# A change to a kernel

A Trainium2 kernel in Tile. Each change is traced through the code before it is run; then its result is given, and at the end why.

## The inputs

From the reference program:

~~~python
D_MODEL = 2048
BATCH = 1
SEQ = 512
DEPTH = 1
CHUNK = 64
Q_BLOCK = 128
HEAD_DIM = 64
N_HEADS_DIFF = D_MODEL // (4 * HEAD_DIM)
N_HEADS_SB = D_MODEL // (4 * HEAD_DIM)
N_HEADS_CH = D_MODEL // (4 * HEAD_DIM)
DIFF_WIDTH = N_HEADS_DIFF * 2 * HEAD_DIM
SB_WIDTH = N_HEADS_SB * HEAD_DIM
CH_WIDTH = N_HEADS_CH * HEAD_DIM
MIX_WIDTH = DIFF_WIDTH + SB_WIDTH + CH_WIDTH
QKV_WIDTH = 3 * MIX_WIDTH
LEFT_CHUNKS = 8
BAND = (LEFT_CHUNKS + 1) * CHUNK
MAX_REL = 128
N_REL = (CHUNK - 1) + MAX_REL + 1
D_FF = 5632
CONV_WIDTH = 3
NORM_EPS = 1e-6
SUBLN_EPS = 1e-5
kernel_name = 'hybrid_chunk_causal_diff_sb_band_encoder'
_drawn_inputs = setup_inputs
def setup_inputs(seed: int = 0) -> dict:
    key = jax.random.key(seed)
    ks = jax.random.split(key, 20)
    def nrm(k, shape, scale):
        return jax.random.normal(k, shape, jnp.float32) * scale
    def gain(k, shape):
        return 1.0 + nrm(k, shape, 0.05)
    return {
        'x': nrm(ks[0], (BATCH, SEQ, D_MODEL), 1.0),
        'attn_norm': gain(ks[1], (DEPTH, D_MODEL)),
        'w_qkv': nrm(ks[2], (DEPTH, D_MODEL, QKV_WIDTH), D_MODEL ** -0.5),
        'lambda_q1': nrm(ks[3], (DEPTH, HEAD_DIM), 0.1),
        'lambda_k1': nrm(ks[4], (DEPTH, HEAD_DIM), 0.1),
        'lambda_q2': nrm(ks[5], (DEPTH, HEAD_DIM), 0.1),
        'lambda_k2': nrm(ks[6], (DEPTH, HEAD_DIM), 0.1),
        'diff_subln': gain(ks[7], (DEPTH, 2 * HEAD_DIM)),
        'sb_norm': gain(ks[8], (DEPTH, N_HEADS_SB, HEAD_DIM)),
        'rel_bias': nrm(ks[9], (DEPTH, N_HEADS_CH, N_REL), 0.2),
        'ch_norm': gain(ks[10], (DEPTH, N_HEADS_CH, HEAD_DIM)),
        'w_o': nrm(ks[11], (DEPTH, MIX_WIDTH, D_MODEL), MIX_WIDTH ** -0.5),
        'ffn_norm': gain(ks[12], (DEPTH, D_MODEL)),
        'w_gate': nrm(ks[13], (DEPTH, D_MODEL, D_FF), D_MODEL ** -0.5),
        'w_up': nrm(ks[14], (DEPTH, D_MODEL, D_FF), D_MODEL ** -0.5),
        'conv_w': nrm(ks[15], (DEPTH, CONV_WIDTH, D_FF), CONV_WIDTH ** -0.5),
        'conv_b': nrm(ks[16], (DEPTH, D_FF), 0.02),
        'w_down': nrm(ks[17], (DEPTH, D_FF, D_MODEL), D_FF ** -0.5),
        'final_norm': gain(ks[18], (D_MODEL,)),
    }
def setup_inputs(seed=0):
    import zlib
    import numpy as np
    out = dict(_drawn_inputs(seed))
    spreads = {}
    factors = {'lambda_q1': 4.379,
     'lambda_k1': 3.175,
     'lambda_q2': 64.0,
     'sb_norm': 2.939,
     'ch_norm': 2.73,
     'conv_b': 6.856,
     'diff_subln': 4.242,
     'ffn_norm': 3.115}
    for name, (base, spread) in spreads.items():
        noise = np.random.default_rng([zlib.crc32(name.encode()), seed]).standard_normal(out[name].shape)
        drawn = base * np.exp(spread * noise) if base else spread * noise
        out[name] = jnp.asarray(drawn.astype(out[name].dtype))
    for name, factor in factors.items():
        out[name] = (out[name] * factor).astype(out[name].dtype)
    return out
~~~

## The kernel

This version passes the check below. Parts that the changes do not touch are left out, as marked.

~~~python
from contextlib import ExitStack
import concourse.bass as bass
import concourse.tile as tile
from concourse import mybir
from concourse.masks import make_identity
from concourse._compat import with_exitstack
F32 = mybir.dt.float32
F32R = mybir.dt.float32r
AF = mybir.ActivationFunctionType
ALU = mybir.AluOpType
PSUM = bass.MemoryType.PSUM
DRAM = bass.MemoryType.DRAM
P = 128
S = 512
D = 2048
KT = D // P
NB = S // P
HD = 64
NFT = 44
CH = 4
NCH = NFT // CH
NSEV = 32
NEG = -3.0e38
SB_WAIT = 28
NORM_EPS = 1e-6
SUBLN_EPS = 1e-5
LAM_INIT = 0.2
WID = [512, 384, 256, 128]
OFF = [128, 640, 1024, 0]
TRI = 1280
PAD = 128
C_AN, C_FN, C_LN, C_CB, C_CW, C_SUB, C_SB, C_CH, C_END = 0, 16, 32, 48, 92, 224, 225, 229, 233
@with_exitstack
def trunk(ctx, tc, xT, wqkv, wo, wo15, wgu, wd, par, lam4, rel, out):
    nc = tc.nc
    sync, act, dve, pool, pe = nc.sync, nc.scalar, nc.vector, nc.gpsimd, nc.tensor
    ctx.enter_context(tc.manual_schedule(engines={mybir.EngineType.PE}))
    const = ctx.enter_context(tc.tile_pool(name="const", bufs=1))
    wraw = ctx.enter_context(tc.tile_pool(name="wraw", bufs=2))
    wspl = ctx.enter_context(tc.tile_pool(name="wspl", bufs=3))
    big = ctx.enter_context(tc.tile_pool(name="big", bufs=1))
    dram = ctx.enter_context(tc.tile_pool(name="dram", bufs=1, space=DRAM))
    ps_acc = ctx.enter_context(tc.tile_pool(name="ps_acc", bufs=4, space=PSUM))
    ps_att = ctx.enter_context(tc.tile_pool(name="ps_att", bufs=4, space=PSUM))
    def split(hi, lo, src):
        act.copy(out=hi, in_=src)
        dve.tensor_tensor(out=lo, in0=src, in1=hi.bitcast(F32), op=ALU.subtract)
    def mm3(o, l, r, start, stop, on=False):
        for i, (x, y) in enumerate(((0, 1), (1, 0), (0, 0))):
            pe.matmul(o, l[x], r[y], start=start and i == 0, stop=stop and i == 2, skip_group_check=on)
    def load_unit(src, to=None):
        raw = wraw.tile([P, 2048], F32, tag="raw", name="raw")
        sync.dma_start(raw, src)
        halves = []
        for h in range(2):
            if to is None:
                wh = wspl.tile([P, 1024], F32R, tag="wh", name="wh")
                wl = wspl.tile([P, 1024], F32R, tag="wl", name="wl")
# ... lines 59 to 63 left out
    def acc_bank(name="acc"):
        return ps_acc.tile([P, S], F32, tag="acc", name=name)
    def att_bank(name="att"):
        return ps_att.tile([P, S], F32, tag="att", name=name)
    def rsqrt(dst, ssq, n, eps, tmp, key, bufs=6, tag="t2"):
        w = ssq.shape[-1]
        v = tmp.tile([P, S], F32, tag=tag, name=f"v_{key}", bufs=bufs)[:, 0:w]
        dve.tensor_scalar(out=v, in0=ssq, scalar1=1.0 / n, scalar2=eps, op0=ALU.mult, op1=ALU.add)
        y = tmp.tile([P, S], F32, tag=tag, name=f"y_{key}", bufs=bufs)[:, 0:w]
        act.activation(y, v, AF.Ln)
        act.activation(y, y, AF.Exp, scale=-0.5)
        q = tmp.tile([P, S], F32, tag=tag, name=f"q_{key}", bufs=bufs)[:, 0:w]
        act.activation(q, y, AF.Square)
        dve.scalar_tensor_tensor(out=q, in0=q, scalar=-0.5, in1=v, op0=ALU.mult, op1=ALU.mult)
        dst = q if dst is None else dst
        dve.scalar_tensor_tensor(out=dst, in0=q, scalar=1.5, in1=y, op0=ALU.add, op1=ALU.mult)
        return dst
    pt = const.tile([P, C_END], F32, name="pt")
    act.dma_start(pt, par)
    act.preload_act_table_set("natural_log_exp_and_others")
    y_dram = dram.tile([P, KT, S], F32, name="y_dram")
    x_dram = dram.tile([P, KT, S], F32, name="x_dram")
    ab_dram = dram.tile([P, 2, NSEV, S // 2], F32, name="ab_dram")
    t_dram = dram.tile([P, 4, NSEV // 2, S // 2], F32, name="t_dram")
    a_dram = dram.tile([P, NFT - NSEV, S], F32, name="a_dram")
    c_dram = [dram.tile([P, NB, D], F32, name=f"c_dram{i}") for i in range(NSEV // 16)]
    b_dram = dram.tile([P, KT // 2, 4, S // 2], F32, name="b_dram")
    def feature_tiles(tag, name, dtype=F32R):
        pairs = [big.tile([P, 2, S], dtype, tag=f"{tag}{j}", name=f"{name}{j}") for j in range(KT // 2)]
        return [t[:, i, :] for t in pairs for i in range(2)]
    hh, hl = feature_tiles("bh", "hh"), feature_tiles("bl", "hl")
    rs1 = const.tile([P, S], F32, tag="rs", name="rs1")
    rs1c = const.tile([P, NB], F32, name="rs1c")
    nlam = const.tile([P, 1], F32, name="nlam")
    subg = const.tile([P, 1], F32, name="subg")
    ident = const.tile([P, P], F32, name="ident")
    ones_r = const.tile([P, P], F32R, name="ones_r")
    ones = ones_r.bitcast(F32)
    pair1 = const.tile([P, P], F32R, name="pair1")
    def part(h, k):
        return h[0][k], h[1][k]
    h1 = (hh, hl)
    def project_T(halves, h, dst, ks=range(KT), first=0, last=KT - 1):
        for k in ks:
            wh, wl = halves[k // 8]
            c = (k % 8) * P
            mm3(dst, (wh[:, c : c + P], wl[:, c : c + P]), part(h, k), k == first, k == last)
    def start_up(tmp, places, load_next):
        units = [[], []]
        xs = []
        def load_w(u, h, piece=0, pieces=1):
            if h == piece == 0:
                raw[0] = wraw.tile([P, 2048], F32, tag="raw", name="raw")
            if piece == 0:
                wh = wspl.tile([P, 1024], F32R, tag="wh", name="wh")
                wl = wspl.tile([P, 1024], F32R, tag="wl", name="wl")
                units[u].append((wh, wl))
            wh, wl = units[u][h]
            n = 1024 // pieces
            src, dst = slice(h * 1024 + piece * n, h * 1024 + (piece + 1) * n), slice(piece * n, (piece + 1) * n)
            sync.dma_start(raw[0][:, src], wqkv[u, :, src])
            split(wh[:, dst], wl[:, dst], raw[0][:, src])
        def split_x(j, i):
            k = 2 * j + i
            gain = pt[:, C_AN + k : C_AN + k + 1]
            act.activation(hh[k], xs[j][:, i, :], AF.Copy, scale=gain)
            dve.scalar_tensor_tensor(
                out=hl[k], in0=xs[j][:, i, :], scalar=gain, in1=hh[k].bitcast(F32), op0=ALU.mult, op1=ALU.subtract
            )
        raw = [None]
        ssum = tmp.tile([P, S], F32, tag="t2", name="ssum")
        for j in range(KT // 2):
            pool_, tag = places[j]
            xs.append(pool_.tile([P, 2, S], F32, tag=tag, name="xin"))
# ... lines 138 to 157 left out
    def input_scale(tmp, ssum):
        ssq = att_bank("ssq1")
        pe.matmul(ssq, ones, ssum, start=True, stop=True)
        rsqrt(rs1, ssq, D, NORM_EPS, tmp, "n1")
    def input_scale_columns():
        tr = att_bank("tr1")
        for i in range(NB):
            pe.transpose(out=tr[:, i * P : (i + 1) * P], in_=rs1[:, i * P : (i + 1) * P], identity=ident)
        dve.tensor_copy(rs1c, tr.rearrange("p (i t) -> p i t", t=P)[:, :, 0])
    def constants(tmp, khigh):
# ... lines 168 to 174 left out
        dist = tmp.tile([P, S], F32, tag="bias", name="dist", bufs=2)
# ... lines 176 to 179 left out
        scr = tmp.tile([P, S], F32, tag="t2", name="scr")
# ... lines 181 to 192 left out
    with ExitStack() as actx:
        qk = actx.enter_context(tc.tile_pool(name="qk", bufs=2))
        vp = actx.enter_context(tc.tile_pool(name="vp", bufs=4))
        tmp = actx.enter_context(tc.tile_pool(name="tmp", bufs=6))
        f5 = actx.enter_context(tc.tile_pool(name="f5", bufs=4))
        r10 = actx.enter_context(tc.tile_pool(name="r10", bufs=2))
        sm = actx.enter_context(tc.tile_pool(name="sm", bufs=3))
        LO, HI = slice(0, HD), slice(HD, P)
        khp = actx.enter_context(tc.tile_pool(name="khp", bufs=1))
        khigh = [khp.tile([P, S], F32R, tag=f"kh{c}", name=f"kh{c}") for c in range(2)]
        def values_unit(m, s, banks, halves):
            for kk in range(8):
                k = 8 * s + kk
# ... lines 206 to 218 left out
        def values_out(m, banks):
            vs = []
            for g in range(2):
                if m < 4:
                    v = vp.tile([P, 2, NB, P], F32R, tag="v", name="v")
                    vs.append((v[:, 0], v[:, 1]))
                else:
                    v = vp.tile([P, NB, 5 * HD], F32R, tag="v", name="vv")
# ... lines 227 to 247 left out
        def project_head(n, nxt):
            u = HEADS_AT + 2 * n
            q_bank, k_bank = acc_bank("q"), acc_bank("k")
            for j, bank in enumerate((q_bank, k_bank)):
# ... lines 252 to 255 left out
                f = tmp.tile([P, S], F32, tag="t2", name="f")
                scale = HD**-0.5 if j == 0 else 1.0
                dve.scalar_tensor_tensor(out=f, in0=bank, scalar=scale, in1=rs1, op0=ALU.mult, op1=ALU.mult)
                a0 = qk.tile([P, S], F32R, tag=f"a0{j}", name=f"a0{j}")
                a1 = qk.tile([P, S], F32R, tag=f"a1{j}", name=f"a1{j}")
# ... lines 261 to 278 left out
        def parts():
            ts = [r10.tile([P, PAD + TRI], F32R, tag=t, name=t) for t in ("rh", "rl")]
            for t in ts:
                pool.memset(t[:, 0:PAD].bitcast(F32), 0.0)
            return [t[:, PAD:] for t in ts], [t for t in ts]
        def by_key(p, j):
            return (p[:, 0 : 2 * P], 2) if j == NB - 1 else (p[:, PAD + OFF[j] : PAD + OFF[j] + WID[j]], j)
        def block_scores(qkh, c, i, bank):
            q, k, kh = qkh
            qt, kt = slice(i * P, (i + 1) * P), slice(0, max(i + 1, 2) * P)
            pe.matmul(bank[:, kt], q[c][:, qt], k[c][:, kt], start=True, stop=False)
            pe.matmul(bank[:, kt], q[c][:, qt], kh[c][:, kt], start=False, stop=True)
        UOFF = [0, 128, 384, 768]
        def softmax_block(qkh, c, i, bias, dst, sums, n):
# ... lines 293 to 295 left out
            mx = sm.tile([P, 1], F32, tag="mx", name="mx")
# ... lines 297 to 308 left out
        def transposed(w):
            (ph, pl), p = parts()
            for j in reversed(range(NB)):
                bank = att_bank("tr")
                for i in range(j, NB):
                    o = UOFF[i] + j * P
                    pe.transpose(out=bank[:, (i - j) * P : (i - j + 1) * P], in_=w[:, o : o + P], identity=ident)
                t = slice(OFF[j], OFF[j] + WID[j])
                split(ph[:, t], pl[:, t], bank[:, 0 : WID[j]])
                yield 1
            return p
        def values_pair(c, v, p, c_tile, o):
            bank = att_bank("pv")
            first, second = (slice(3 * HD, 5 * HD), slice(2 * HD, 4 * HD)) if c == 0 else (slice(0, P), slice(HD, 3 * HD))
            for j in range(NB):
                (ph, i), (pl, _) = by_key(p[0], j), by_key(p[1], j)
                pe.matmul(bank[:, i * P : S], v[:, j, second], pl, start=j == 0, stop=False)
                pe.matmul(bank[:, i * P : S], v[:, j, first], ph, start=False, stop=j == NB - 1)
            rows, other = ((LO, HI), (HI, LO))[c]
            act.copy(out=c_tile[rows], in_=bank[other])
            dve.tensor_tensor(out=o[rows], in0=bank[rows], in1=c_tile[rows], op=ALU.add)
        def finish(o, summer, n, eps, gain, slot):
            sq = tmp.tile([P, S], F32, tag="t2", name="osq")
            act.activation(sq, o, AF.Square)
            sh = tmp.tile([P, S], F32R, tag="t2", name="osh")
            sl = tmp.tile([P, S], F32R, tag="t2", name="osl")
# ... lines 335 to 340 left out
            def last():
                split(y1[0][slot], y1[1][slot], o)
# ... lines 343 to 347 left out
        def o_tile():
            return tmp.tile([P, S], F32, tag="t2", name="o")
        def diff_head(h, qkh, vs):
            bias = bias_diff
            dve.tensor_scalar(out=bias, in0=bias, scalar1=0.5, scalar2=None, op0=ALU.mult)
            w = f5.tile([P, TRI], F32, tag="f5", name="w")
            for i in reversed(range(NB)):
                n = (i + 1) * P
                pr = f5.tile([P, 2, S], F32, tag="f5", name="pr")
                sums = sm.tile([P, 2], F32, tag="sums", name="sums")
                for c in range(2):
                    softmax_block(qkh, c, i, bias, pr[:, c, 0:n], sums, c)
                r = sm.tile([P, 2], F32, tag="r", name="r")
# ... lines 361 to 385 left out
        def pair_out(vs, p0, p1, gain, slot):
            v = vs()
            o, ct = o_tile(), tmp.tile([P, S], F32, tag="t2", name="ct")
            values_pair(0, v, p0, ct, o)
            yield 2
            values_pair(1, v, p1, ct, o)
            yield 1
            yield from finish(o, pair1, HD, NORM_EPS, gain, slot)
        def chunk_pair(p, qkh, vs):
            ws = []
            for c in range(2):
                bias = tmp.tile([P, S], F32, tag="bias", name="rbias", bufs=2)
                pool.dma_start(bias, rel[2 * p + c])
                dve.memset(bias[0:HD, S - HD : S], NEG)
                w = f5.tile([P, TRI], F32, tag="f5", name="w")
                ws.append(w)
                for i in reversed(range(NB)):
                    n = (i + 1) * P
                    sums = sm.tile([P, 2], F32, tag="sums", name="sums")
                    t = w[:, UOFF[i] : UOFF[i] + n]
                    softmax_block(qkh, c, i, bias, t, sums, 0)
                    r = sm.tile([P, 2], F32, tag="r", name="r")
# ... lines 408 to 416 left out
        def stick_pair(p, qkh, vs):
            def strictly_before(t, fill):
                for i in range(NB):
                    o = UOFF[i] + i * P
                    pool.affine_select(
                        out=t[:, o : o + P],
                        in_=t[:, o : o + P],
                        pattern=[[-1, P]],
                        compare_op=ALU.is_gt,
                        fill=fill,
                        base=0,
                        channel_multiplier=1,
                    )
            zs = []
            for c in range(2):
                z = f5.tile([P, TRI], F32, tag="f5", name="z")
# ... lines 433 to 439 left out
                l = f5.tile([P, TRI], F32, tag="f5", name="l")
# ... lines 441 to 457 left out
        TOTAL = {diff_head: 30, stick_pair: 33 + SB_WAIT, chunk_pair: 39}
        NH, HEADS_AT = 16, 16
        ready, vtiles, pending = {}, {}, []
        def unit_order():
            yield from (HEADS_AT, HEADS_AT + 1)
            for n in range(NH):
                if n + 1 < NH:
                    yield from (HEADS_AT + 2 * n + 2, HEADS_AT + 2 * n + 3)
                if n + 2 < NH:
                    yield n + 2
        def load_last():
            raw = wraw.tile([P, 4, P], F32, tag="raw", name="wlast")
            sync.dma_start(raw, wo15)
            wh = wspl.tile([P, 4, P], F32R, tag="wh", name="whl")
            wl = wspl.tile([P, 4, P], F32R, tag="wl", name="wll")
            split(wh, wl, raw)
            return wh, wl
# ... lines 475 to 477 left out
        def load_next():
            if order:
                src = order.pop(0)
                ahead.append(load_last() if src is None else load_unit(src))
        def nxt():
            load_next()
            return ahead.pop(0)
        def head(n):
            f, i = ((diff_head, n), (stick_pair, n - 8), (chunk_pair, n - 12))[(n >= 8) + (n >= 12)]
            return f(i, ready.pop(n), lambda: vtiles[n // 2][n % 2]), TOTAL[f]
        def following(n):
            yield from project_head(n + 1, nxt)
            m, s = (n + 2) // 2, n % 2
            if s == 0:
                vbanks[:] = [acc_bank("v0"), acc_bank("v1")]
            yield from values_unit(m, s, vbanks, nxt())
            if s == 1:
                vtiles[m] = values_out(m, vbanks)
        def weave(n, others, count, lead=0, slack=0, last=True):
            att, total = head(n)
            done, emitted = 0, lead
            for _ in range(lead):
                next(others)
            for w in att:
                done += w
                while emitted < count and (emitted - lead) * (total + slack) < done * (count - lead):
                    emitted += 1
                    next(others, None)
            for _ in others if last else ():
                pass
        def load_y(k, n):
            yi = wraw.tile([P, 4, S], F32, tag="raw", name="yi")
            sync.dma_start(yi[:, 0:n, :], y_dram[:, k : k + n, :])
            for i in range(n):
                split(y1[0][k + i], y1[1][k + i], yi[:, i, :])
# ... lines 513 to 541 left out
        first = project_head(0, nxt)
        for _ in range(KT):
# ... lines 544 to 546 left out
        for _ in first:
# ... lines 548 to 559 left out
    rs2 = const.tile([P, S], F32, tag="rs", name="rs2")
    h2p = ctx.enter_context(tc.tile_pool(name="h2p", bufs=1))
    ssum2 = h2p.tile([P, S], F32, tag="ssum", name="ssum2")
    h2 = []
    for n in "hl":
        pairs = [h2p.tile([P, 2, S], F32R, tag=f"h2{n}{j}", name=f"h2{n}{j}") for j in range(KT // 2)]
        h2.append([t[:, i, :] for t in pairs for i in range(2)])
    with ExitStack() as actx:
        st = actx.enter_context(tc.tile_pool(name="st2", bufs=3))
        def residual(m, bank):
            xr = st.tile([P, S], F32, tag="xr", name="xr")
# ... lines 571 to 573 left out
            xg = st.tile([P, S], F32, tag="t2", name="xg2")
# ... lines 575 to 578 left out
            sq = st.tile([P, S], F32, tag="t2", name="sq2")
# ... lines 580 to 591 left out
    with ExitStack() as actx:
        fp = actx.enter_context(tc.tile_pool(name="fp", bufs=2))
        r4 = actx.enter_context(tc.tile_pool(name="r4", bufs=5))
        HS = S // 2
        def convolved(f, g):
            cv = fp.tile([P, S], F32, tag="cv", name="cv", bufs=1)
# ... lines 598 to 615 left out
        def new_g():
            g = fp.tile([P, 2 + 2 * S], F32, tag="g", name="g")
            pool.memset(g[:, 0:2], 0.0)
            return g, g[:, 2 + S : 2 + 2 * S]
        def store(f, u):
            if f < NSEV:
                pool.dma_start(ab_dram[:, :, f, :], u.rearrange("p (a b) -> p a b", b=HS))
            else:
                pool.dma_start(a_dram[:, f - NSEV, :], u)
        def tile_before(f):
            ts = [second[f % 2 * 2 + t][0].bitcast(F32)[:, 3, :] for t in range(2)]
            for t in range(2):
                sync.dma_start(ts[t], ab_dram[:, t, f - 4, :])
            return ts
        def token_sums(f, b11, b12, u, t12, t34):
            b21, b22 = u[:, 0:HS], u[:, HS:S]
            t1, t2, t3, t4 = t12[:, 0:HS], t12[:, HS:S], t34[:, 0:HS], t34[:, HS:S]
            dve.tensor_tensor(out=t1, in0=b11, in1=b12, op=ALU.subtract)
            dve.tensor_tensor(out=t3, in0=b22, in1=b12, op=ALU.subtract)
            for dst, x, y in ((t2, b22, t1), (t4, t2, b21)):
                dve.scalar_tensor_tensor(out=dst, in0=x, scalar=-1.0, in1=y, op0=ALU.mult, op1=ALU.subtract)
            for n, t in ((0, t12), (2, t34)):
                pool.dma_start(t_dram[:, n : n + 2, f // 8 * 4 + f % 4, :], t.rearrange("p (a b) -> p a b", b=HS))
# ... lines 639 to 653 left out
        def parts_of(pool_, tag, j, src, n):
            p = [pool_.tile([P, 4, HS], F32R, tag=f"{tag}{x}{j}", name=f"{tag}{x}{j}") for x in "hl"]
            split(p[0][:, 0:n, :], p[1][:, 0:n, :], src[:, 0:n, :])
            return p
        def sums(j):
            xt = r4.tile([P, 2, S], F32, tag="r", name="xt")
            b = r4.tile([P, 4, HS], F32, tag="r", name="b")
            t = r4.tile([P, 4, HS], F32, tag="r", name="t")
            sync.dma_start(xt, x_dram[:, j :: KT // 2, :])
            for dst, i, tok in ((0, 0, slice(HS, S)), (1, 0, slice(0, HS)), (slice(2, 4), 1, slice(0, S))):
                dst = b[:, dst, :] if i == 0 else b[:, dst, :].rearrange("p a b -> p (a b)")
                dve.scalar_tensor_tensor(
                    out=dst,
                    in0=xt[:, i, tok],
                    scalar=pt[:, C_FN + j + 8 * i : C_FN + j + 8 * i + 1],
                    in1=rs2[:, tok],
                    op0=ALU.mult,
                    op1=ALU.mult,
                )
            pool.dma_start(b_dram[:, j], b)
            dve.tensor_tensor(out=t[:, 0, :], in0=b[:, 1, :], in1=b[:, 0, :], op=ALU.subtract)
            dve.tensor_tensor(out=t[:, 2, :], in0=b[:, 3, :], in1=b[:, 0, :], op=ALU.subtract)
            for n, x, y in ((1, b[:, 3, :], t[:, 0, :]), (3, t[:, 1, :], b[:, 2, :])):
                dve.scalar_tensor_tensor(out=t[:, n, :], in0=x, scalar=-1.0, in1=y, op0=ALU.mult, op1=ALU.subtract)
            return parts_of(big, "b", j, t, 4)
        def blocks(j):
            b = r4.tile([P, 3, HS], F32, tag="r", name="b")
            sync.dma_start(b, b_dram[:, j, 1:4, :])
            return parts_of(h2p, "h2", j, b, 3)
        def strassen(f, first=False, last=False):
            half = slice(0, 1024), slice(1024, 2048)
            g, u = new_g()
            def block(name):
                return r4.tile([P, 1024], F32, tag="r", name=name)
            a21 = block("a21") if first else None
            a11 = block("a11")
            z = wraw.tile([P, 2, 1024], F32, tag="raw", name="z")
# ... lines 691 to 698 left out
            def later():
                a12, a22 = block("a12"), block("a22")
                sync.dma_start(a12, wgu[f, 0][:, half[1]])
                sync.dma_start(a22, wgu[f, 1][:, half[1]])
                return a12, a22
            def halves(src):
                wh = wspl.tile([P, 1024], F32R, tag="wh", name="wh")
                wl = wspl.tile([P, 1024], F32R, tag="wl", name="wl")
                split(wh, wl, src)
                return wh, wl
            def add(dst, x):
                dve.tensor_tensor(out=dst, in0=dst, in1=x, op=ALU.add)
            bank1, bank2 = acc_bank("c1"), acc_bank("c2")
            lo, hi = slice(0, HS), slice(HS, S)
            before = None
            U = fp.tile([P, HS], F32, tag="U", name="U", bufs=2)
            X = fp.tile([P, HS], F32, tag="X", name="X", bufs=1)
            def product(w, comb, n, dst, start, stop):
                for k in range(8):
                    c = slice(k * P, (k + 1) * P)
                    h = comb[k]
                    mm3(dst, (w[0][:, c], w[1][:, c]), (h[0][:, n, :], h[1][:, n, :]), start and k == 0, stop and k == 7, True)
            def p1(start):
                product(w1, second, 0, bank1[:, lo], start, not start)
            def p6(start):
                product(w6, sums_, 1, bank1[:, hi], start, not start)
            def p57():
                product(halves(z[:, 0, :]), sums_, 0, bank2[:, lo], True, False)
                product(halves(z[:, 1, :]), sums_, 2, bank2[:, hi], False, True)
            def snap1():
                act.copy(out=U, in_=bank1[:, lo])
                dve.tensor_tensor(out=U, in0=bank1[:, hi], in1=U, op=ALU.add)
            def snap2():
                dve.tensor_tensor(out=X, in0=bank2[:, lo], in1=U, op=ALU.add)
                dve.tensor_tensor(out=u[:, hi], in0=bank2[:, hi], in1=X, op=ALU.add)
            def p2():
                product(w2, second, 1, bank1[:, lo], False, True)
                act.copy(out=g[:, 2 : 2 + HS], in_=bank1[:, lo])
            def p3(bank, alone):
                product(halves(a12), second, 2, bank[:, lo], alone, alone)
            def p4(alone=False):
                product(halves(a22), sums_, 3, bank2[:, hi], False, True)
                if alone:
                    dve.tensor_tensor(out=u[:, lo], in0=bank2[:, hi], in1=U, op=ALU.add)
# ... lines 743 to 805 left out
            store(f, u)
            if before is not None:
                token_sums(f, *before, u, g[:, 2 : 2 + S], cv)
            return silu
        NPLAIN = 4
        for f in range(NPLAIN):
            plain(f)
            if f == 0:
                sums_ = [sums(j) for j in range(KT // 2)]
        second = []
        for f in range(NPLAIN, NFT):
            silu = strassen(f, f == NPLAIN, f == NFT - 1)
    with ExitStack() as actx:
        ep = actx.enter_context(tc.tile_pool(name="ep", bufs=3))
        rw = actx.enter_context(tc.tile_pool(name="rw", bufs=2))
        HS = S // 2
        with tc.issue_after(silu):
            act.preload_act_table_set("natural_log_exp_and_others")
        def pair(n, dtype=F32R, name="w"):
            pool_, tag, j = (big, "b", n) if n < 8 else (h2p, "h2", n - 8)
            return [pool_.tile([P, 1024], dtype, tag=f"{tag}{x}{j}", name=f"{name}{x}") for x in "hl"]
        def gated(c, n):
            raw = wraw.tile([P, CH, S], F32, tag="raw", name="araw")
            sync.dma_start(raw, a_dram[:, c * CH - NSEV : (c + 1) * CH - NSEV, :])
            ah, al = [], []
            for i in range(CH // 2):
                h, l = [t.rearrange("p (a b) -> p a b", b=S) for t in pair(n + i, name="a")]
                split(h, l, raw[:, 2 * i : 2 * i + 2, :])
                ah += [h[:, n, :] for n in range(2)]
                al += [l[:, n, :] for n in range(2)]
            return ah, al
        def down(units, a, add, t=slice(0, S), between=None):
            w = t.stop - t.start
            for g, halves in enumerate(units):
                for mm in range(4):
                    m = g * 4 + mm
                    bank = att_bank("dn")[:, 0:w]
                    for i in range(CH):
                        wh, wl = halves[mm // 2]
                        o = (mm % 2) * S + i * P
                        mm3(
                            bank,
                            (wh[:, o : o + P], wl[:, o : o + P]),
                            (a[0][i][:, t], a[1][i][:, t]),
                            i == 0,
                            i == CH - 1,
                        )
                    add(m, t, bank)
                if between is not None:
                    next(between, None)
        ORDER = [(n, b) for b in range(2) for n in (1, 5, 7, 6)] + [(n, b) for b in range(2) for n in (2, 3, 4)]
        def features(c, n, b):
            src = early.pop(0) if early else ep.tile([P, 1024], F32, tag="e", name="f")
            if n <= 3:
                k = (c + 2 * b + int(n > 1)) * CH
                pool.dma_start(src, ab_dram[:, int(n == 3), k : k + CH, :].rearrange("p a b -> p (a b)"))
            else:
                k = (c // 2 + b) * CH
                t = {5: 0, 6: 1, 7: 2, 4: 3}[n]
                pool.dma_start(src, t_dram[:, t, k : k + CH, :].rearrange("p a b -> p (a b)"))
            i = ORDER.index((n, b))
            p = pair(10 + i if i < 6 else i - 6, name="f")
            split(*p, src)
            return p
        raws = [0]
        def weights(c, g):
            raws[0] += 1
            raw = (wraw, rw)[raws[0] % 2].tile([P, 2048], F32, tag="raw", name="raw")
            sync.dma_start(raw, wd[c, g])
            return [raw.rearrange("p (m i c) -> p m i c", m=4, i=4)[:, :, 2 * h : 2 * h + 2, :] for h in range(2)]
        def seven(c, g, fs, more):
            r1, r6 = [acc_bank("r1") for _ in range(2)], [acc_bank("r6") for _ in range(2)]
            r5, r7 = [att_bank("r5") for _ in range(2)], [att_bank("r7") for _ in range(2)]
            s2 = []
            def add(dst, x, y):
                dve.tensor_tensor(out=dst, in0=x, in1=y, op=ALU.add)
            def product(n, b, srcs, bank, first=False):
                f = fs[n, b]
                for h in range(2):
                    wh = wspl.tile([P, 1024], F32R, tag="wh", name="wh")
                    wl = wspl.tile([P, 1024], F32R, tag="wl", name="wl")
                    hv, lv = [w.rearrange("p (i m c) -> p m i c", i=2, m=4) for w in (wh, wl)]
                    src = srcs(h)
                    split(hv, lv, src)
                    for i in range(2):
                        o, w = (2 * h + i) * HS, slice(i * S, (i + 1) * S)
                        for t in range(2):
                            k = slice(o + t * P, o + (t + 1) * P)
                            e = h == i == 1
                            mm3(
                                bank[t],
                                (f[0][:, k], f[1][:, k]),
                                (wh[:, w], wl[:, w]),
                                first and b == h == i == 0,
                                b == 1 and e,
                                True,
                            )
                next(more, None)
            def summed(dst, x, y):
                def src(h):
                    add(dst[h], x[h], y[h])
                    return dst[h]
                return src
            U = ep.tile([P, 2, S], F32, tag="u", name="U", bufs=1)
            def out_tile():
                return ep.tile([P, 2, S], F32, tag="e", name="c")
            def put(e, row, t):
                col = slice((g + row) * S, (g + row + 1) * S)
                pool.dma_start(c_dram[c // 4][:, 2 * t : 2 * t + 2, col], e)
            for b in range(2):
                a11, a21, a22 = weights(c + 2 * b, g), weights(c + 2 * b, g + 1), weights(c + 2 * b + 1, g + 1)
                s = [t.rearrange("p (m i c) -> p m i c", m=4, i=2) for t in pair(8 + b, F32, "s")]
                s2.append(s)
                product(1, b, lambda h: a11[h], r1, True)
                if b:
                    for t in range(2):
                        act.copy(out=U[:, t, :], in_=r1[t])
                product(5, b, summed(a22, a21, a22), r5, True)
                product(7, b, summed(a21, a21, a11), r7, True)
                product(6, b, summed(s, a22, a11), r6, True)
            e = out_tile()
            for t in range(2):
                add(U[:, t, :], r6[t], U[:, t, :])
                add(e[:, t, :], r5[t], U[:, t, :])
            for t in range(2):
                add(e[:, t, :], r7[t], e[:, t, :])
            put(e, 1, 1)
            for b in range(2):
                a12, a22 = weights(c + 2 * b + 1, g), weights(c + 2 * b + 1, g + 1)
                product(2, b, lambda h: a12[h], r1)
                if b:
                    e1 = out_tile()
                    for t in range(2):
                        act.copy(out=e1[:, t, :], in_=r1[t])
                    put(e1, 0, 0)
                product(3, b, summed(s2[b], s2[b], a12), r5)
                if b:
                    e2 = out_tile()
                    for t in range(2):
                        add(e2[:, t, :], r5[t], U[:, t, :])
                    put(e2, 0, 1)
                product(4, b, lambda h: a22[h], r7)
            for t in range(2):
                add(U[:, t, :], r7[t], U[:, t, :])
            put(U, 1, 0)
        fs = {}
        early = [t for b in range(2) for t in pair(8 + b, F32, "f")]
        def load_features(c, lag, n=1):
            for _ in range(lag):
                yield
            for k in ORDER:
                fs[k] = features(c, *k)
                yield
        c0 = NSEV // CH
        for _ in load_features(0, 0):
            pass
        for c in range(0, c0, 4):
            seven(c, 0, fs, iter(()))
            more = load_features(c + 4, 4) if c + 4 < c0 else iter(())
            seven(c, 2, dict(fs), more)
            for _ in more:
                pass
        x2 = []
        for n in range(10, 14):
            for t in pair(n, F32, "x"):
                t = t.rearrange("p (a b) -> p a b", b=S)
                pool.dma_start(t, x_dram[:, len(x2) : len(x2) + 2, :])
                x2 += [t[:, n, :] for n in range(2)]
        def plus(m, t, bank):
            dve.tensor_tensor(out=x2[m][:, t], in0=bank, in1=x2[m][:, t], op=ALU.add)
        def turned():
            yield
            for g in range(4):
                cs = []
                for c in c_dram:
                    cs.append(rw.tile([P, NB, S], F32, tag="raw", name="cs"))
# ... lines 982 to 984 left out
                for mm in range(4):
                    x = x2[4 * g + mm]
                    bank = acc_bank("ct")
                    for t in range(NB):
                        pe.transpose(
                            out=bank[:, t * P : (t + 1) * P], in_=cs[0][:, t, mm * P : (mm + 1) * P], identity=ident
                        )
                    dve.tensor_tensor(out=x, in0=x, in1=bank, op=ALU.subtract if g % 2 else ALU.add)
                yield
        ssum3 = h2p.tile([P, S], F32, tag="ssum", name="ssum3")
        def squares(m, t, bank):
            plus(m, t, bank)
            sq = rw.tile([P, S], F32, tag="raw", name="sq3")
            act.activation(sq[:, t], x2[m][:, t], AF.Square)
            if m == 0:
                pool.tensor_copy(ssum3[:, t], sq[:, t])
            else:
                e = pool if m < 14 else dve
                e.tensor_tensor(out=ssum3[:, t], in0=ssum3[:, t], in1=sq[:, t], op=ALU.add)
        def last_norm(t, queues):
            w = t.stop - t.start
            ssq = att_bank("ssq3")[:, 0:w]
            pe.matmul(ssq, ones, ssum3[:, t], start=True, stop=True)
            rsqrt(rs3[:, t], ssq, D, NORM_EPS, ep, "n3", 3, "e")
            yield
            for m in range(KT):
                dve.scalar_tensor_tensor(
                    out=x2[m][:, t],
                    in0=x2[m][:, t],
                    scalar=pt[:, C_LN + m : C_LN + m + 1],
                    in1=rs3[:, t],
                    op0=ALU.mult,
                    op1=ALU.mult,
                )
                queues[m % len(queues)].dma_start(out[:, m, t], x2[m][:, t])
                if m % 6 == 5:
                    yield
            yield
        rest = turned()
        a = gated(c0, 14)
        for c in range(c0, NCH - 1):
            down((load_unit(wd[c, g]) for g in range(4)), a, plus, between=rest)
            a = gated(c + 1, 8 if c == c0 else 14)
        rs3 = const.tile([P, S], F32, tag="rs", name="rs3")
# ... lines 1029 to 1033 left out
        for _ in last_norm(t1, (sync, act)):
# ... lines 1035 to 1037 left out
    def unit(w):
        return w.reshape(KT, P, P).transpose(1, 0, 2).reshape(P, 2048)
    w = np.asarray(i["w_qkv"])[0]
    units, heads = [], []
# ... lines 1042 to 1056 left out
    col = lambda a: np.asarray(a).reshape(-1, P).T
# ... lines 1058 to 1077 left out
def kernel(**inputs):
# ... lines 1079 to 1085 left out
    for name, a in _layout(inputs).items():
        a = np.ascontiguousarray(a)
        arrays[f"in_{name}"] = a
        args.append(nc.dram_tensor(f"in_{name}", a.shape, _mybir.dt.from_np(a.dtype), kind="ExternalInput").ap())
    args.append(nc.dram_tensor("out_0", (P, KT, S), F32, kind="ExternalOutput").ap())
# ... lines 1091 to 1095 left out
~~~

## The check

Each version is built for the chip and then run in the instruction-level simulator with its race detector on. The run must end, and the outputs must be finite and agree with the reference within bounds. A version can fail by a data race, a semaphore race, a deadlock, NaN or inf, wrong values, a read of memory that it has not written, or a refusal by the build. The simulator fills memory that was never written with NaN and refuses most reads of bytes that still belong to an earlier tile. Tile gives a tile its slot at its first write; tiles of one tag take their slots in the order in which the code first writes them, while other ready work may be reordered; a deadlock over slots is found when the kernel is built.

## Change 1, to the kernel above

~~~diff
--- before.py
+++ after.py
@@ -816,8 +816,9 @@
         for f in range(NPLAIN, NFT):
             silu = strassen(f, f == NPLAIN, f == NFT - 1)
     with ExitStack() as actx:
-        ep = actx.enter_context(tc.tile_pool(name="ep", bufs=3))
         rw = actx.enter_context(tc.tile_pool(name="rw", bufs=2))
+        ectx = actx.enter_context(ExitStack())
+        ep = ectx.enter_context(tc.tile_pool(name="ep", bufs=1))
         HS = S // 2
         with tc.issue_after(silu):
             act.preload_act_table_set("natural_log_exp_and_others")
@@ -854,8 +855,10 @@
                 if between is not None:
                     next(between, None)
         ORDER = [(n, b) for b in range(2) for n in (1, 5, 7, 6)] + [(n, b) for b in range(2) for n in (2, 3, 4)]
-        def features(c, n, b):
-            src = early.pop(0) if early else ep.tile([P, 1024], F32, tag="e", name="f")
+        early = [t for b in range(2) for t in pair(8 + b, F32, "f")]
+        def features(c, i):
+            n, b = ORDER[i]
+            src = early.pop(0) if early else ep.tile([P, 1024], F32, tag="f", name="f", bufs=2)
             if n <= 3:
                 k = (c + 2 * b + int(n > 1)) * CH
                 pool.dma_start(src, ab_dram[:, int(n == 3), k : k + CH, :].rearrange("p a b -> p (a b)"))
@@ -863,7 +866,8 @@
                 k = (c // 2 + b) * CH
                 t = {5: 0, 6: 1, 7: 2, 4: 3}[n]
                 pool.dma_start(src, t_dram[:, t, k : k + CH, :].rearrange("p a b -> p (a b)"))
-            i = ORDER.index((n, b))
+            return src
+        def feature_parts(i, src):
             p = pair(10 + i if i < 6 else i - 6, name="f")
             split(*p, src)
             return p
@@ -873,98 +877,146 @@
             raw = (wraw, rw)[raws[0] % 2].tile([P, 2048], F32, tag="raw", name="raw")
             sync.dma_start(raw, wd[c, g])
             return [raw.rearrange("p (m i c) -> p m i c", m=4, i=4)[:, :, 2 * h : 2 * h + 2, :] for h in range(2)]
-        def seven(c, g, fs, more):
-            r1, r6 = [acc_bank("r1") for _ in range(2)], [acc_bank("r6") for _ in range(2)]
-            r5, r7 = [att_bank("r5") for _ in range(2)], [att_bank("r7") for _ in range(2)]
-            s2 = []
-            def add(dst, x, y):
-                dve.tensor_tensor(out=dst, in0=x, in1=y, op=ALU.add)
-            def product(n, b, srcs, bank, first=False):
-                f = fs[n, b]
-                for h in range(2):
-                    wh = wspl.tile([P, 1024], F32R, tag="wh", name="wh")
-                    wl = wspl.tile([P, 1024], F32R, tag="wl", name="wl")
-                    hv, lv = [w.rearrange("p (i m c) -> p m i c", i=2, m=4) for w in (wh, wl)]
-                    src = srcs(h)
-                    split(hv, lv, src)
-                    for i in range(2):
-                        o, w = (2 * h + i) * HS, slice(i * S, (i + 1) * S)
-                        for t in range(2):
-                            k = slice(o + t * P, o + (t + 1) * P)
-                            e = h == i == 1
-                            mm3(
-                                bank[t],
-                                (f[0][:, k], f[1][:, k]),
-                                (wh[:, w], wl[:, w]),
-                                first and b == h == i == 0,
-                                b == 1 and e,
-                                True,
-                            )
-                next(more, None)
-            def summed(dst, x, y):
-                def src(h):
-                    add(dst[h], x[h], y[h])
-                    return dst[h]
-                return src
-            U = ep.tile([P, 2, S], F32, tag="u", name="U", bufs=1)
-            def out_tile():
+        def add(dst, x, y):
+            dve.tensor_tensor(out=dst, in0=x, in1=y, op=ALU.add)
+        class Seven:
+            def __init__(self, c, g, fs):
+                self.c, self.g, self.fs = c, g, fs
+                self.banks, self.s2 = {}, {}
+            def load(self):
+                c, g = self.c, self.g
+                w = {}
+                for b in range(2):
+                    w["11", b], w["21", b], w["22", b] = [
+                        weights(c + 2 * b + i, g + j) for i, j in ((0, 0), (0, 1), (1, 1))
+                    ]
+                for b in range(2):
+                    w["12", b], w["x22", b] = weights(c + 2 * b + 1, g), weights(c + 2 * b + 1, g + 1)
+                self.w = w
+            def prepare(self, k):
+                if k == 0:
+                    self.load()
+                n, b = ORDER[k // 2]
+                h, w = k % 2, self.w
+                if n == 6 and h == 0:
+                    self.s2[b] = [t.rearrange("p (m i c) -> p m i c", m=4, i=2) for t in pair(8 + b, F32, "s")]
+                a = {key: w[key, b][h] for key in ("11", "21", "22", "12", "x22")}
+                if n in (1, 2, 4):
+                    self.src = a[{1: "11", 2: "12", 4: "x22"}[n]]
+                else:
+                    s2 = self.s2[b][h] if n in (6, 3) else None
+                    dst, x, y = {
+                        5: (a["22"], a["21"], a["22"]),
+                        7: (a["21"], a["21"], a["11"]),
+                        6: (s2, a["22"], a["11"]),
+                        3: (s2, s2, a["12"]),
+                    }[n]
+                    add(dst, x, y)
+                    self.src = dst
+            def parts(self, between):
+                src = self.src
+                wh = wspl.tile([P, 1024], F32R, tag="wh", name="wh")
+                wl = wspl.tile([P, 1024], F32R, tag="wl", name="wl")
+                hv, lv = [w.rearrange("p (i m c) -> p m i c", i=2, m=4) for w in (wh, wl)]
+                act.copy(out=hv, in_=src)
+                between()
+                dve.tensor_tensor(out=lv, in0=src, in1=hv.bitcast(F32), op=ALU.subtract)
+                self.ws = wh, wl
+            def multiply(self, k):
+                n, b = ORDER[k // 2]
+                h = k % 2
+                r = {1: "1", 2: "1", 5: "5", 3: "5", 7: "7", 4: "7", 6: "6"}[n]
+                if r not in self.banks:
+                    new = acc_bank if r in "16" else att_bank
+                    self.banks[r] = [new(f"r{r}") for _ in range(2)]
+                f = self.fs[n, b]
+                for i in range(2):
+                    o, w = (2 * h + i) * HS, slice(i * S, (i + 1) * S)
+                    for t in range(2):
+                        q = slice(o + t * P, o + (t + 1) * P)
+                        mm3(
+                            self.banks[r][t],
+                            (f[0][:, q], f[1][:, q]),
+                            (self.ws[0][:, w], self.ws[1][:, w]),
+                            n in (1, 5, 6, 7) and b == h == i == 0,
+                            b == h == i == 1,
+                            True,
+                        )
+            def put(self, e, row, t):
+                col = slice((self.g + row) * S, (self.g + row + 1) * S)
+                pool.dma_start(c_dram[self.c // 4][:, 2 * t : 2 * t + 2, col], e)
+            def out_tile(self):
                 return ep.tile([P, 2, S], F32, tag="e", name="c")
-            def put(e, row, t):
-                col = slice((g + row) * S, (g + row + 1) * S)
-                pool.dma_start(c_dram[c // 4][:, 2 * t : 2 * t + 2, col], e)
-            for b in range(2):
-                a11, a21, a22 = weights(c + 2 * b, g), weights(c + 2 * b, g + 1), weights(c + 2 * b + 1, g + 1)
-                s = [t.rearrange("p (m i c) -> p m i c", m=4, i=2) for t in pair(8 + b, F32, "s")]
-                s2.append(s)
-                product(1, b, lambda h: a11[h], r1, True)
-                if b:
+            def sums(self, k):
+                r = self.banks
+                if k == 12:
+                    self.U = ep.tile([P, 2, S], F32, tag="u", name="U")
                     for t in range(2):
-                        act.copy(out=U[:, t, :], in_=r1[t])
-                product(5, b, summed(a22, a21, a22), r5, True)
-                product(7, b, summed(a21, a21, a11), r7, True)
-                product(6, b, summed(s, a22, a11), r6, True)
-            e = out_tile()
-            for t in range(2):
-                add(U[:, t, :], r6[t], U[:, t, :])
-                add(e[:, t, :], r5[t], U[:, t, :])
-            for t in range(2):
-                add(e[:, t, :], r7[t], e[:, t, :])
-            put(e, 1, 1)
-            for b in range(2):
-                a12, a22 = weights(c + 2 * b + 1, g), weights(c + 2 * b + 1, g + 1)
-                product(2, b, lambda h: a12[h], r1)
-                if b:
-                    e1 = out_tile()
+                        act.copy(out=self.U[:, t, :], in_=r["1"][t])
+                elif k == 17:
+                    self.e = self.out_tile()
                     for t in range(2):
-                        act.copy(out=e1[:, t, :], in_=r1[t])
-                    put(e1, 0, 0)
-                product(3, b, summed(s2[b], s2[b], a12), r5)
-                if b:
-                    e2 = out_tile()
+                        add(self.U[:, t, :], r["6"][t], self.U[:, t, :])
+                        add(self.e[:, t, :], r["5"][t], self.U[:, t, :])
+                elif k == 18:
                     for t in range(2):
-                        add(e2[:, t, :], r5[t], U[:, t, :])
-                    put(e2, 0, 1)
-                product(4, b, lambda h: a22[h], r7)
-            for t in range(2):
-                add(U[:, t, :], r7[t], U[:, t, :])
-            put(U, 1, 0)
-        fs = {}
-        early = [t for b in range(2) for t in pair(8 + b, F32, "f")]
-        def load_features(c, lag, n=1):
-            for _ in range(lag):
-                yield
-            for k in ORDER:
-                fs[k] = features(c, *k)
-                yield
+                        add(self.e[:, t, :], r["7"][t], self.e[:, t, :])
+                    self.put(self.e, 1, 1)
+                elif k == 26:
+                    e = self.out_tile()
+                    for t in range(2):
+                        act.copy(out=e[:, t, :], in_=r["1"][t])
+                    self.put(e, 0, 0)
+                elif k == 28:
+                    e = self.out_tile()
+                    for t in range(2):
+                        add(e[:, t, :], r["5"][t], self.U[:, t, :])
+                    self.put(e, 0, 1)
+                elif k == 30:
+                    for t in range(2):
+                        add(self.U[:, t, :], r["7"][t], self.U[:, t, :])
+                    self.put(self.U, 1, 0)
         c0 = NSEV // CH
-        for _ in load_features(0, 0):
-            pass
-        for c in range(0, c0, 4):
-            seven(c, 0, fs, iter(()))
-            more = load_features(c + 4, 4) if c + 4 < c0 else iter(())
-            seven(c, 2, dict(fs), more)
-            for _ in more:
-                pass
+        NSTEP = 2 * len(ORDER)
+        fs = [{} for _ in range(0, c0, 4)]
+        units = [Seven(c, g, fs[c // 4]) for c in range(0, c0, 4) for g in (0, 2)]
+        FIRST = {4: 0, 5: 1, 6: 4, 7: 8, 8: 9, 9: 12, 10: 16, 11: 19, 12: 20, 13: 22}
+        NEXT = dict(enumerate((9, 19, 20, 21, 22, 23, 26, 27, 36, 37, 44, 47, 48, 50)))
+        at = {s: (0, i) for i, s in FIRST.items()}
+        for n in range(1, len(fs)):
+            at.update({(2 * n - 1) * NSTEP + s: (n, i) for i, s in NEXT.items()})
+        wanted = [(0, i) for i in range(4)] + [at[s] for s in sorted(at)]
+        loaded = []
+        def load_features():
+            if wanted:
+                n, i = wanted.pop(0)
+                loaded.append(features(4 * n, i))
+        def split_features(n, i):
+            fs[n][ORDER[i]] = feature_parts(i, loaded.pop(0))
+        for _ in range(4):
+            load_features()
+        for i in range(4):
+            split_features(0, i)
+        E = mybir.EngineType
+        with tc.manual_schedule(engines={E.PE, E.DVE, E.Activation, E.SP, E.Pool}):
+            for _ in range(2):
+                load_features()
+            units[0].prepare(0)
+            for s in range(len(units) * NSTEP + 3):
+                u, k = divmod(s, NSTEP)
+                if u < len(units):
+                    v, q = divmod(s + 1, NSTEP)
+                    units[u].parts(lambda: units[v].prepare(q) if v < len(units) else None)
+                    units[u].multiply(k)
+                if u > 0:
+                    units[u - 1].sums(k + NSTEP)
+                if u < len(units):
+                    units[u].sums(k)
+                if s in at:
+                    split_features(*at[s])
+                    load_features()
+        ectx.close()
+        lp = actx.enter_context(tc.tile_pool(name="lp", bufs=3))
         x2 = []
         for n in range(10, 14):
             for t in pair(n, F32, "x"):
@@ -1005,7 +1057,7 @@
             w = t.stop - t.start
             ssq = att_bank("ssq3")[:, 0:w]
             pe.matmul(ssq, ones, ssum3[:, t], start=True, stop=True)
-            rsqrt(rs3[:, t], ssq, D, NORM_EPS, ep, "n3", 3, "e")
+            rsqrt(rs3[:, t], ssq, D, NORM_EPS, lp, "n3", 3)
             yield
             for m in range(KT):
                 dve.scalar_tensor_tensor(
~~~

### Trace

1. The hunks, in order.
 - Pools: `rw` is entered before `ep`. `ep` moves to an inner `ectx` with `bufs=1`.
 - `features` is cut into a load (`features`) and a split (`feature_parts`), indexed by `i`. Its staging tag is now "f" with `bufs=2`, and `early` moves up.
 - `seven` becomes the class `Seven`: ten raw loads per unit, operand preparation, split, matmul and sums as separate calls.
 - A driver loop of 115 steps runs four units under `manual_schedule` for five engines, with the tables FIRST and NEXT.
 - `ectx.close()`, then the pool `lp`, whose tag "t2" serves `rsqrt`.

2. Space and pool nesting. The old `ep` held "e" 3 × 4 KiB and "u" 4 KiB, 16 KiB in all. The new one holds "f" 2 × 4, "e" 4 and "u" 4, again 16 KiB. `lp` holds 3 × 2 KiB once `ep` is closed. `ep` is the last pool entered when `ectx.close()` runs, so the nesting stays last-in first-out; the later exit of `actx` finds `ectx` empty. The only printed use of `ep` after the close was `rsqrt`, and it now takes `lp`, asking for 3 buffers for its three tiles v, y and q. Lines 1029 to 1037 are partly left out and are not judged.

3. Are the features matched first-in first-out? `wanted` begins with (0,0) to (0,3), then the values of `at` by ascending step. `split_features(*at[s])` runs at ascending s and pops `loaded` from the front. Four loads and four splits come before the loop, then two loads, then one load per split. So i=4 and i=5 are waiting when step 0 pops i=4. The keys of `at` are 0 to 22 for set 0 and 28+9=37 to 28+50=78 for set 1, with no collision. The orders agree.

4. Is each feature split before its multiply? Product i runs at steps 2i and 2i+1, and a split comes at the end of its step. FIRST: i=4 at 0, needed at 8; i=7 at 8, needed at 14; i=9 at 12, needed at 18; i=11 at 19, needed at 22; i=13 at 22, needed at 26. The others also lie earlier. NEXT, counted from step 28 and needed at 28+2i: i=0 at 9 for 28; i=7 at 27 for 42; i=10 at 44 for 48; i=12 at 48 for 52; i=13 at 50 for 54. Each `fs[n, b]` has its writer first.

5. Does a set-1 split overwrite a set-0 feature still wanted? The pair tags of `big` and `h2p` have one buffer. Unit 1 uses i at 28+2i and 28+2i+1, and the replacement comes at 28+NEXT[i]. i=0: used to 1, replaced at 9. i=5: 11 against 23. i=9: 19 against 37. i=13: 27 against 50. Every replacement lies after the last read in code order, so the slot wait points backward.

6. The raw slots are the likeliest deadlock. `load` calls `weights` ten times with four slots. The counter begins with `rw`, so `rw` takes 11₀, 22₀, 21₁, 12₀, 12₁ and `wraw` takes 21₀, 11₁, 22₁, x22₀, x22₁. The SP queue stops at 21₁ until 11₀ or 22₀ is released, whose last reads are the sums for (6,0), `prepare(6)` and `prepare(7)`. Those sums need only 11₀ and the modified 22₀, both loaded. Product (1,1) at step 8 needs 11₁, the fourth load, present. 21₁ and 22₁ are first wanted by `prepare(10)`. 22₁ takes the slot of 21₀, freed after the split at step 5. 12₀ takes the other `rw` slot.

7. Later in the unit: x22₀ waits for 11₁ or 22₁, last read by `prepare(15)`, and is wanted at step 20. 12₁ waits for 21₁, last read in the split of step 13. x22₁ takes the remaining `wraw` slot. The next unit is loaded from `prepare(0)` inside step 27: 11₀ takes the slot of 12₀ (last read by `prepare(19)`), 21₀ that of x22₀ (step 21), 22₀ that of 12₁ (`prepare(25)`), 11₁ that of x22₁ (the subtract of step 27). Step 28 needs only 11₀, ahead of the blocked loads. SP carries nothing else in the block, and no instruction awaited by a blocked load needs a later load.

8. `between()` runs `prepare` of the next step after `act.copy(out=hv, in_=src)` and before the subtract that still reads `src`. Does it ever write `src`? Step 2 has src 22₀[0], `prepare(3)` writes 22₀[1]. Step 3 has 22₀[1], `prepare(4)` writes 21₀[0]. Step 5 has 21₀[1], `prepare(6)` writes s2[0]. Step 17 has 12₀[1], `prepare(18)` writes s2[0]. Step 18 to 19 changes half. At step 27 the next unit only loads. `src = self.src` is taken before `between()`, so the name is safe as well. No overlap.

9. Are the operands those of the old code? 5 puts 21+22 in 22; 7 puts 21+11 in 21; 6 puts the changed 22 plus 11 in s2; 3 adds 12 to s2. Half h of 6 runs after half h of 5 has changed 22, as before. Product 4 reads a fresh "x22". The operands and indices agree.

10. PSUM sums. `sums(12)` copies r1, complete at step 9, before product 2 begins at 16. `sums(17)` reads r6 (done at 15) and r5 (done at 11), before product 3 writes r5 at 18. `sums(18)` reads r7 (done at 13), before product 4 at 20. `sums(26)` reads r1 done at 23; k=28 reads r5 done at 25; k=30 reads r7 done at 27. The start flag is set only on the first matmul into each bank for n in (1, 5, 6, 7), so 2, 3 and 4 accumulate; the Trainium skill's PSUM page says a matmul without `first_mm` adds where the bits are set. `b == h == i == 1` puts stop on the last piece.

11. Banks across units. The next r1 is wanted at k=0, after the read at 26; r6 was freed at 17. The next r5 is wanted at k=2, after sums(28) at k=0. The next r7 is wanted at k=4, after sums(30) at k=2. Four slots per pool suffice. The range ends at s=114, which gives the last unit k=28, 29 and 30, so its last two blocks are written.

12. The tiles of one buffer. "u" is written at 12 and stored at 30, which is step 2 of the next unit, before that unit's 12. "e" is written at 17 and stored at 18, written at 26 and stored there, written at 28 and stored there. Each rewrite waits for an earlier Pool DMA. That DMA waits for DVE or ACT work and "f" slots freed by earlier splits, all earlier in code. No cycle forms.

13. The s2 tiles share tags with `early`. The early tiles serve features 0 to 3, all split before the loop, and s2 is first written by `prepare(6)`. The next unit's s2[1] follows the last use at step 25. `x2` later reuses pairs 10 to 13, whose last readers are the multiplies of unit 3.

14. Legality. ACT and DVE read PSUM and write SBUF, Pool only starts DMAs, and the 4-D views are those of the old `split`. How `manual_schedule` nests inside the outer one, which already holds PE, is builder behaviour that the Trainium skill does not say; no printed line makes it fail.

15. Weighing. No fault has been found. The riskiest new access is the batch of ten raw loads over four slots; it is closed by 11₀ and 22₀ being released by `prepare(7)`, before 21₁ is wanted by `prepare(10)`. The in-place sums before the subtract close by the alternation of h. The forecast is a pass, with the rest of the doubt on unseen lines and the nested schedule.

Verdict before the run: it passes the check (chance of passing: 85 in 100).

### Result

The version passed the check.

## Why change 1 passed

A near version was refused by the build:

~~~text
AssertionError: In a pool, same tags must have the same bufs, align_bytes and offset, but bufs 3 != 1 or align_bytes 32 != 32 or offset None != None for e
  line 1082, in trunk: down(kept, a, squares, t1, last_norm(t0, (sync,)))
  line 855, in down: next(between, None)
  line 1057, in last_norm: rsqrt(rs3[:, t], ssq, D, NORM_EPS, ep, "n3", 3, "e")
  line 70, in rsqrt: v = tmp.tile([P, S], F32, tag=tag, name=f"v_{key}", bufs=bufs)[:, 0:w]
~~~

From that version to this one:

~~~diff
--- before.py
+++ after.py
@@ -817,6 +817,7 @@
             silu = strassen(f, f == NPLAIN, f == NFT - 1)
     with ExitStack() as actx:
-        ep = actx.enter_context(tc.tile_pool(name="ep", bufs=3))
         rw = actx.enter_context(tc.tile_pool(name="rw", bufs=2))
+        ectx = actx.enter_context(ExitStack())
+        ep = ectx.enter_context(tc.tile_pool(name="ep", bufs=1))
         HS = S // 2
         with tc.issue_after(silu):
@@ -946,9 +947,9 @@
                 pool.dma_start(c_dram[self.c // 4][:, 2 * t : 2 * t + 2, col], e)
             def out_tile(self):
-                return ep.tile([P, 2, S], F32, tag="e", name="c", bufs=1)
+                return ep.tile([P, 2, S], F32, tag="e", name="c")
             def sums(self, k):
                 r = self.banks
                 if k == 12:
-                    self.U = ep.tile([P, 2, S], F32, tag="u", name="U", bufs=1)
+                    self.U = ep.tile([P, 2, S], F32, tag="u", name="U")
                     for t in range(2):
                         act.copy(out=self.U[:, t, :], in_=r["1"][t])
@@ -1015,4 +1016,6 @@
                     split_features(*at[s])
                     load_features()
+        ectx.close()
+        lp = actx.enter_context(tc.tile_pool(name="lp", bufs=3))
         x2 = []
         for n in range(10, 14):
@@ -1055,5 +1058,5 @@
             ssq = att_bank("ssq3")[:, 0:w]
             pe.matmul(ssq, ones, ssum3[:, t], start=True, stop=True)
-            rsqrt(rs3[:, t], ssq, D, NORM_EPS, ep, "n3", 3, "e")
+            rsqrt(rs3[:, t], ssq, D, NORM_EPS, lp, "n3", 3)
             yield
             for m in range(KT):
~~~

The easiest place to break was the scratch space of `rsqrt` in the last norm. It sets `bufs` on each tile it makes: `v`, `y` and `q` are all requested under one tag with the count passed in.

In the kernel before the change, the call asked for tag "e" with 3 in `ep`, whose default was 3. `features` and `out_tile` took "e" at that default, so the counts agreed.

The near version set `bufs=1` on "e" in `out_tile` but left the call `rsqrt(rs3[:, t], ssq, D, NORM_EPS, ep, "n3", 3, "e")`. The build refused it at `v`, with "bufs 3 != 1" for e. The rule comes from that message: in a pool, the same tag must have the same bufs.

Here `rsqrt(rs3[:, t], ssq, D, NORM_EPS, lp, "n3", 3)` leaves `ep`. In `lp` the default tag "t2" is requested with 3 for all three tiles, and no other printed line uses `lp`. In `ep`, "e" and "u" take the default of 1, and "f" has a single request with `bufs=2`. `ectx.close()` runs while `ep` is the last pool entered, and `lp` opens only afterwards.

The new step order holds as well: feature splits and bank reads wait only on earlier code, and the raw loads held back for a slot wait on reads, some later in the code, that need no later load.

The trace in hindsight. Step 2 bears on what the near version shows: it moves `rsqrt` to `lp` with 3 buffers for `v`, `y` and `q`. It does not test whether requests for one tag agree in bufs, the rule the build enforced.

Recounts agree: 115 steps, ten raw loads over four slots, set 1 splits at 37 to 78, and `ep` at 16 KiB before and after.

Step 14 left the nested `manual_schedule` open, and step 2 left some lines around `last_norm` unjudged. The result settles both for the build and the simulator; nothing on a chip was run. The final ranking put the raw loads first. The trace closed that risk soundly, but the near version's failure does not test it.

To carry over. When a change gives a tag a new `bufs`, or moves a helper such as `rsqrt` to another pool, list every request for that tag in that pool, including defaults and counts passed through the helper, and check that they are equal.
